# A change to a kernel

A Trainium2 kernel in Tile. Each change is traced through the code before it is run; then its result is given, and at the end why.

## The inputs

From the reference program:

~~~python
D_MODEL = 1024
BATCH = 1
SEQ = 256
DEPTH = 2
CHUNK = 64
N_MEM = 256
HEAD_DIM = 64
MIX_WIDTH = (D_MODEL * 3) // 4
N_MIX_HEADS = MIX_WIDTH // HEAD_DIM
MEM_WIDTH = D_MODEL - MIX_WIDTH
N_MEM_HEADS = MEM_WIDTH // HEAD_DIM
D_FF = 2816
DECAY_LORA = 64
AAA_LORA = 64
GATE_LORA = 128
Q_BLOCK = 128
N_MIXERS = 2
N_RWKV = (DEPTH + 1) // 2
N_SB = DEPTH // 2
ALPHA = (2 * DEPTH) ** 0.25
BETA = (8 * DEPTH) ** -0.25
LN_EPS = 1e-5
LNX_EPS = 64e-5
RWKV_SHIFT = 3 * MIX_WIDTH + DECAY_LORA + AAA_LORA + GATE_LORA
RWKV_IN = RWKV_SHIFT + MEM_WIDTH
SB_IN = 3 * MIX_WIDTH + MEM_WIDTH
kernel_name = "hybrid_rwkv7_stickbreak_macaron_deepnorm"
_drawn_inputs = setup_inputs
def setup_inputs(seed: int = 0) -> dict:
    key = jax.random.key(seed)
    ks = jax.random.split(key, 32)
    f32 = jnp.float32
    d, f, c = D_MODEL, D_FF, MIX_WIDTH
    def nrm(k, shape, scale):
        return jax.random.normal(k, shape, f32) * scale
    return {
        "x": nrm(ks[0], (BATCH, SEQ, d), 1.0),
        "mem": nrm(ks[1], (BATCH, N_MEM, d), 1.0),
        "ffn1_w_gate": nrm(ks[2], (DEPTH, d, f), d ** -0.5),
        "ffn1_w_up": nrm(ks[3], (DEPTH, d, f), d ** -0.5),
        "ffn1_w_down": nrm(ks[4], (DEPTH, f, d), BETA * f ** -0.5),
        "ffn2_w_gate": nrm(ks[5], (DEPTH, d, f), d ** -0.5),
        "ffn2_w_up": nrm(ks[6], (DEPTH, d, f), d ** -0.5),
        "ffn2_w_down": nrm(ks[7], (DEPTH, f, d), BETA * f ** -0.5),
        "ln_g": 1.0 + nrm(ks[8], (DEPTH, 3, d), 0.02),
        "ln_b": nrm(ks[9], (DEPTH, 3, d), 0.02),
        "w_out": nrm(ks[10], (DEPTH, d, d), BETA * d ** -0.5),
        "w_mem_kv": nrm(ks[11], (d, 2 * MEM_WIDTH), d ** -0.5),
        "rwkv_w_in": nrm(ks[12], (N_RWKV, d, RWKV_IN), d ** -0.5),
        "rwkv_mu": jax.random.uniform(ks[13], (N_RWKV, RWKV_SHIFT), f32),
        "rwkv_w0": jax.random.uniform(ks[14], (N_RWKV, c), f32, -6.0, -1.0),
        "rwkv_w_up": nrm(ks[15], (N_RWKV, DECAY_LORA, c), 0.1 * DECAY_LORA ** -0.5),
        "rwkv_a0": nrm(ks[16], (N_RWKV, c), 0.5),
        "rwkv_a_up": nrm(ks[17], (N_RWKV, AAA_LORA, c), 0.5 * AAA_LORA ** -0.5),
        "rwkv_g_up": nrm(ks[18], (N_RWKV, GATE_LORA, c), GATE_LORA ** -0.5),
        "rwkv_k_k": 1.0 + nrm(ks[19], (N_RWKV, c), 0.1),
        "rwkv_k_a": 1.0 + nrm(ks[20], (N_RWKV, c), 0.1),
        "rwkv_r_k": nrm(ks[21], (N_RWKV, N_MIX_HEADS, HEAD_DIM), 0.1),
        "rwkv_lnx_g": 1.0 + nrm(ks[22], (N_RWKV, c), 0.02),
        "rwkv_lnx_b": nrm(ks[23], (N_RWKV, c), 0.02),
        "sb_w_in": nrm(ks[24], (N_SB, d, SB_IN), d ** -0.5),
    }
def setup_inputs(seed=0):
    import zlib
    import numpy as np
    out = dict(_drawn_inputs(seed))
    spreads = {}
    factors = {'rwkv_w_up': 8.0,
     'rwkv_k_k': 5.52,
     'rwkv_k_a': 3.299,
     'rwkv_lnx_g': 27.489,
     'rwkv_lnx_b': 74.033,
     'mem': 2.807,
     'rwkv_r_k': 4.077}
    for name, (base, spread) in spreads.items():
        noise = np.random.default_rng([zlib.crc32(name.encode()), seed]).standard_normal(out[name].shape)
        drawn = base * np.exp(spread * noise) if base else spread * noise
        out[name] = __import__('jax').numpy.asarray(drawn.astype(out[name].dtype))
    for name, factor in factors.items():
        out[name] = (out[name] * factor).astype(out[name].dtype)
    return out
~~~

## The kernel

This version passes the check below. Parts that the changes do not touch are left out, as marked.

~~~python
import heapq
import math
import random
from contextlib import contextmanager
from itertools import chain
import numpy as np
import concourse.bass as bass
import concourse.tile as tile
from concourse import mybir
from concourse._compat import with_exitstack
F32 = mybir.dt.float32
F32R = mybir.dt.float32r
I32 = mybir.dt.int32
AF = mybir.ActivationFunctionType
ALU = mybir.AluOpType
AX = mybir.AxisListType
PSUM = bass.MemoryType.PSUM
P = 128
D = 1024
KT = D // P
SEQ = 256
NHALF = SEQ // P
DEPTH = 2
C = 64
HD = 64
MIX = 768
NT = MIX // P
NH = MIX // HD
MEMW = 256
NMH = MEMW // HD
DFF = 2816
FC = 256
NFC = DFF // FC
ALPHA = (2 * DEPTH) ** 0.25
LN_EPS = 1e-5
LNX_EPS = 64e-5
SHIFT = 2560
NEG = -1e30
NRAW = 10
NHI = 9
NLO = 9
HEAD = 1
LAGS = ((5, 8), (4, 8))
FIRST = 2
PRE = (0, 3)
RW = dict(p0=0, p1=0, p2=0, p3=0, p4=0, lb=0, sub=14, rb=0.5, kq=1, nat=0.5, dy=4, dt=2, c0=1.0, c1=1, c2=1.5, c3=2, t0=0, t1=10)
SB = dict(z0=3.0, z1=0, ln=2.0, e0=1.0, e1=1.5, o=6.0)
HOLD = (2, 4)
TAIL = (2, 2)
AHEAD = dict(PE=0.0, DVE=200.0, ACT=0.0)
WAIT = 10.7565
SWITCH = 192.08
SHY = 1000.0
BOOST = 18.0075
BESIDE = (True, False)
WHOLE = (((0, 1, 2, 3, 4, 5, 6, 8, 9, 10), (0, 1, 2, 4, 5, 6, 7, 8, 9)), ((), ()))
LINE = 16
MEMTAG = "gu"
PARTED = (1,)
ORDERS = ((0, 1, 2, 3), (3, 0, 1, 2), (3, 0, 1, 2), (3, 0, 1, 2))
BLK = 16
_LEVELS = [16, 32]
def _constants():
    i = np.arange(P)
    c, s = i // C, i % C
    t = np.arange(C)
    cols = {}
    cols["ident"] = np.eye(P)
    tri = np.zeros((P, 2, C + 1))
    for cc in range(2):
        tri[:, cc, :] = (c[:, None] == cc) & (s[:, None] <= np.arange(C + 1)[None, :] - 1)
    cols["tric"] = (-math.exp(-0.5) * tri).reshape(P, -1)
    mqr = np.stack([t[None, :] > s[:, None], t[None, :] >= s[:, None]], 1)
    cols["mqr"] = mqr.reshape(P, -1)
    lv = []
    for b in _LEVELS:
        lv.append((s[:, None] // (2 * b) == t[None, :] // (2 * b)) & (s[:, None] // b % 2 == 1) & (t[None, :] // b % 2 == 0))
    cols["lvl"] = np.stack(lv, 1).reshape(P, -1)
    cols["quad"] = s[:, None] // 32 == np.arange(2)[None, :]
    cols["lane"] = i[:, None] % 32 // BLK == np.arange(2)[None, :]
    cols["tri"] = (i[:, None] >= i[None, :])
    cols["ones"] = np.ones((P, P))
    cols["neg"] = np.where(i[:, None] < i[None, :], 0.0, NEG)
    rk = np.zeros((P, NT, NH))
    for j in range(NT):
        for p in range(2):
            rk[p * HD:(p + 1) * HD, j, 2 * j + p] = 1.0
    cols["hsel"] = rk.reshape(P, -1)
    where, off, arrs = {}, 0, []
    for n, a in cols.items():
        a = np.asarray(a, dtype=np.float32).reshape(P, -1)
        where[n] = (off, off + a.shape[1])
        off += a.shape[1]
        arrs.append(a)
    return np.ascontiguousarray(np.concatenate(arrs, 1)), where
_CONST, _WHERE = _constants()
class Op:
    __slots__ = ("i", "eng", "calls", "took", "lag", "after", "opens", "closes", "pri", "func", "port", "left", "ready",
                 "end", "users", "kb", "turns", "mode", "share", "spent", "fine", "parts", "round", "places", "ways")
class Engine_:
    def __init__(self, plan, name, real):
        self.plan, self.name, self.real = plan, name, real
    def __getattr__(self, method):
        return lambda *a, **k: self.plan.add(self.name, getattr(self.real, method), method, a, k)
SETS = (("Exp", "Tanh"), ("Sigmoid", "Tanh"), ("Ln",), ("Silu", "Tanh"))
LINK = 45.0
AGAIN = 32.0
LAND = 3200.0
WINDOW = 3413.0
ROUNDS = 24
SHAKES = (0.0, 100.0, 300.0)
PATIENCE = 8
SEED = 144
TURN = 47040.0
class Plan:
    def __init__(self, nc):
        self.real = nc
        self.ops, self.seen, self.slots, self.tag_of = [], {}, {}, {}
        self.bias, self.groups, self.lead, self.pools, self.size, self.buffer = 0.0, {}, {}, {}, {}, {}
        self.tensor, self.vector, self.scalar, self.gpsimd, self.sync = (
            Engine_(self, n, getattr(nc, r)) for n, r in
            (("PE", "tensor"), ("DVE", "vector"), ("ACT", "scalar"), ("POOL", "gpsimd"), ("SP", "sync")))
        self.index, self.bundle = {}, None
    @contextmanager
    def together(self):
        self.bundle = []
        yield
        o, self.bundle = self.bundle[0], None
        self.close(o)
    def close(self, o):
        o.turns = [j for j, real in o.after.items() if not real]
        o.after = list(o.after)
        if o.eng != "PE":
            return
        free, t, work = {}, 0.0, 0.0
        for took, places, share in o.parts:
            t = max([t] + [free.get(x, 0.0) for x in places])
            free.update((x, t + took) for x in places)
            work += took * share
        o.took = max(free.values())
        o.share = min(1.0, work / o.took)
    def slot(self, pool, shape, dtype, tag, name, bufs):
        handle = bass.PSumTensorHandle if pool.name == "ps" else bass.SBTensorHandle
        tile = handle(name, list(shape), dtype)[:]
        key = pool.name, tag
        self.tag_of[name] = key
        self.pools[key] = pool
        self.slots[key] = max(bufs, self.slots.get(key, 0))
        self.size[key] = max(-(-int(np.prod(shape[1:])) // LINE) * LINE, self.size.get(key, 0))
        return tile
    def region(self, ap):
        step = ap.ap[0][0]
        p0, f0 = divmod(ap.offset, step) if step else (0, ap.offset)
        dims = tuple((s, n) for s, n in ap.ap[1:] if n > 1 and s)
        key = (f0, dims)
        if key not in self.index:
            idx = np.array([f0])
            for s, n in dims:
                idx = (idx[:, None] + s * np.arange(n)[None, :]).ravel()
            self.index[key] = idx
        return p0 // 32, (p0 + ap.ap[0][1] - 1) // 32 + 1, self.index[key]
    def add(self, eng, fn, method, a, k, either=False):
        if self.bundle and eng == "PE":
            o = self.bundle[0]
# ... lines 165 to 181 left out
    def copy(self, dst, src, scale=None):
        k = {} if scale is None else dict(scale=scale)
        o = self.add("ACT", self.real.scalar.activation, "activation", (dst, src, AF.Copy), k, True)
        act = o.calls, o.took, o.lag, o.port
        if scale is None:
            call = self.real.vector.tensor_copy, (dst, src), {}
        else:
            call = self.real.vector.tensor_scalar, (dst, src, scale, None, ALU.mult), {}
        o.eng = "DVE"
        ptr = [(scale, False)] if isinstance(scale, bass.AP) else []
        self.price(o, "tensor_scalar", [(dst, True), (src, False)] + ptr, *call[1:])
        o.ways = dict(ACT=act, DVE=([call], o.took, o.lag, o.port))
        self.take(o, "ACT")
        return o
    @staticmethod
    def take(o, eng):
        o.eng = eng
        o.calls, o.took, o.lag, o.port = o.ways[eng]
    def touch(self, o, x, w):
# ... lines 201 to 209 left out
        if not st["ops"] and name in self.tag_of:
            key = self.tag_of[name]
            self.in_turn((key, key[0] in ("tmp", "ps") and self.bias < 0.0), o)
        elif st["ops"] and name in self.tag_of and st["ops"][0] != o.i:
            dep.setdefault(st["ops"][0], False)
        if not st["ops"] or st["ops"][-1] != o.i:
            st["ops"].append(o.i)
# ... lines 217 to 251 left out
        else:
            st["reads"].append((o.i, q0, q1, idx))
    def in_turn(self, key, o):
        g = self.groups.setdefault(key, [])
        if not g or g[-1] != o.i:
            g.append(o.i)
    def price(self, o, method, aps, a, k):
        free = lambda x: int(np.prod([n for _, n in x.ap[1:]])) if len(x.ap) > 1 else 1
        sb = lambda x: x.space != PSUM
        o.func, o.port, o.kb = None, False, 0.0
        outs = [x for x, w in aps if w]
        ins = [x for x, w in aps if not w]
# ... lines 264 to 311 left out
    def order(self, given=()):
# ... lines 313 to 342 left out
        def offer(o):
            for e in o.ways or (o.eng,):
                avail[e].append(o)
# ... lines 346 to 349 left out
        def earliest(o):
            t = o.ready
            for key, n in o.places:
                f = free[key]
                if len(f) < n:
                    return None
                t = max(t, f[0][0] if n == 1 else sorted(f)[n - 1][0])
            return t
        while done < len(ops):
# ... lines 359 to 382 left out
            def rank(x):
                t, o = x
                p = o.pri + (t - t_e) * WAIT
                if e == "ACT" and o.func and o.func not in SETS[table]:
                    p += SWITCH
                if e == "PE" and o.mode != mode and mode != (False, False):
                    p += TURN
                return p
# ... lines 391 to 526 left out
    def issue(self, tc):
        order = self.improve()
        real, kind = {}, {}
        def at(x):
            if not isinstance(x, bass.AP) or x.tensor.name not in self.tag_of:
                return x
            key = self.tag_of[x.tensor.name]
            t = real[key, self.buffer[x.tensor.name]]
            width, own = self.size[key], int(np.prod(x.tensor.shape[1:]))
            p0, f0 = divmod(x.offset, own)
            y = bass.AP(t.tensor, p0 * width + f0, [[width, x.ap[0][1]]] + [list(d) for d in x.ap[1:]])
            return y if x.dtype == t.dtype else y.bitcast(x.dtype)
        with tc.manual_schedule():
            for _, _, o in order:
                for x in (x for _, a, k in o.calls for x in chain(a, k.values())):
                    if isinstance(x, bass.AP) and x.tensor.name in o.opens:
                        key = self.tag_of[x.tensor.name]
                        place = key, self.buffer[x.tensor.name]
                        if kind.get(place) != x.tensor.dtype:
                            kind[place] = x.tensor.dtype
                            real[place] = self.pools[key].tile([P, self.size[key]], x.tensor.dtype, bufs=1,
# ... lines 548 to 551 left out
def kernel_body(ctx, tc, const, x, mem, f1g, f1u, f1d, f2g, f2u, f2d, ln_g, ln_b, w_out, w_mem_kv,
                      rw_in, r_mu, r_w0, r_wup, r_a0, r_aup, r_gup, r_kk, r_ka, r_rk, r_lng, r_lnb, sb_in, out):
    nc = Plan(tc.nc)
    pool = lambda name, **k: ctx.enter_context(tc.tile_pool(name=name, bufs=1, **k))
    cp, wp, xp, mp, tp_, psp = (pool("const"), pool("w"), pool("x"), pool("mix"), pool("tmp"), pool("ps", space=PSUM))
    uid = [0]
    def nm(s):
        uid[0] += 1
        return f"{s}_{uid[0]}"
    def new(pool, shape, dtype, tag, name, bufs=1):
        return nc.slot(pool, shape, dtype, tag, nm(name), bufs)
    def ps(tag):
        return new(psp, [P, 512], F32, tag, "ps", 2)
    cst = cp.tile([P, _CONST.shape[1]], F32, tag="cst", name="cst")
    nc.in_turn("load", nc.sync.dma_start(cst[:, :P], const[:, :P]))
    K_ = lambda n: cst[:, _WHERE[n][0]:_WHERE[n][1]]
    ident = K_("ident")
# ... lines 569 to 571 left out
    def bc(ap, axis, shape):
        return ap.unsqueeze(axis).to_broadcast(shape)
    def half_sl(hf):
        return slice(hf * P, (hf + 1) * P)
    def piece(shape, *srcs):
        n = int(np.prod(shape))
# ... lines 578 to 581 left out
        m = shape[-1] // len(srcs)
        made = [nc.sync.dma_start(v(raw)[..., i * m:(i + 1) * m], src) for i, src in enumerate(srcs)]
        for o in made:
            nc.in_turn("load", o)
        first = nc.scalar.activation(hi, raw, AF.Copy)
        nc.in_turn("hi", first)
        made.append(nc.vector.tensor_sub(lo, raw, hi.bitcast(F32)))
        nc.in_turn("lo", made[-1])
        nc.lead.update((o.i, first.i) for o in made + [first])
        return v(hi), v(lo)
    def cols_pieces(w, c0, n, order=None):
        wv = w.rearrange("(k p) c -> p k c", p=P)
        m = D // n
        res = []
        for i in order or range(KT // m):
            h, l = piece((m, n), wv[:, i * m:(i + 1) * m, c0:c0 + n])
            res += [(i * m + j, h[:, j], l[:, j]) for j in range(m)]
        return res
    def mm3(o, sh, sl, wh, wl, start, stop):
        with nc.together():
            nc.tensor.matmul(o, sh, wh, start=start, stop=False)
            nc.tensor.matmul(o, sh, wl, start=False, stop=False)
            nc.tensor.matmul(o, sl, wh, start=False, stop=stop)
    def cols_mm(o, xT, pieces):
        for i, (k, h, l) in enumerate(pieces):
            mm3(o, xT[0][:, k], xT[1][:, k], h, l, i == 0, i == KT - 1)
            yield
    def split_T(src_ps, dst, j0, n):
        hi, lo = dst
        sp = src_ps[:, :n * P].rearrange("p (k t) -> p k t", t=P)
        nc.scalar.activation(hi[:, j0:j0 + n], sp, AF.Copy)
        nc.vector.tensor_sub(lo[:, j0:j0 + n], sp, hi[:, j0:j0 + n].bitcast(F32))
    def to_T(src, dst, j0, n):
        for g in range(0, n, 4):
            m = min(4, n - g)
            pt = ps("tp")
            with nc.together():
                for i in range(m):
                    nc.tensor.transpose(pt[:, i * P:(i + 1) * P], src[:, (g + i) * P:(g + i + 1) * P], ident)
            split_T(pt, dst, j0 + g, m)
    xTt = [xp.tile([P, KT, SEQ], F32R, tag=n, name=n) for n in ("xTh", "xTl")]
    def half_T(hf):
        return tuple(t[:, :, half_sl(hf)] for t in xTt)
    def load_gb(g, b):
        res = []
        for v in (g, b):
            res.append(new(wp, [P, D], F32, "raw", "gb", NRAW))
            nc.in_turn("load", nc.sync.dma_start(res[-1], v.partition_broadcast(P)))
        return res
    def rsqrt(dst, a, n):
        t = new(tp_, [P, NH], F32, "nw", "nw", 2)[:, :n]
        nc.vector.tensor_scalar(dst.bitcast(I32), a.bitcast(I32), -0.5, float(0x5F3759DF - 2 ** 22 - 2 ** 30), ALU.mult, ALU.add)
        for _ in range(3):
            if n == 1:
                nc.vector.scalar_tensor_tensor(t, dst, dst, a, ALU.mult, ALU.mult)
            else:
                nc.vector.tensor_tensor(t, dst, dst, ALU.mult)
                nc.vector.tensor_tensor(t, t, a, ALU.mult)
            nc.vector.scalar_tensor_tensor(dst, t, 1.5, dst, ALU.add, ALU.mult)
    def layer_norm(xt, banks, scale, eps, gb):
# ... lines 642 to 644 left out
        for n in range(2):
            sl = slice(n * 512, (n + 1) * 512)
            nc.vector.scalar_tensor_tensor(xt[:, sl], xt[:, sl], scale, banks[n], ALU.mult, ALU.add)
            nc.vector.bn_stats(st[:, n], xt[:, sl])
# ... lines 649 to 651 left out
        for n in range(2):
            sl = slice(n * 512, (n + 1) * 512)
            nc.vector.scalar_tensor_tensor(xt[:, sl], xt[:, sl], mv[:, 0:1], g[:, sl], ALU.subtract, ALU.mult)
            nc.vector.scalar_tensor_tensor(xt[:, sl], xt[:, sl], mv[:, 2:3], b[:, sl], ALU.mult, ALU.add)
    xs = [None] * NHALF
    xT = [half_T(hf) for hf in range(NHALF)]
    acc = [None] * NHALF
    todo = [0] * NHALF
    def open_acc(hf):
        acc[hf] = [ps(f"acc{hf}"), ps(f"acc{hf}")]
    def turn_x(hf):
        to_T(xs[hf], xT[hf], 0, KT)
    def chain_work(f):
        def g(*a, **k):
            nc.bias -= BOOST
            r = f(*a, **k)
            nc.bias += BOOST
            return r
        return g
    def chain_steps(gen):
        while True:
            nc.bias -= BOOST
            try:
                n = next(gen)
            except StopIteration:
                nc.bias += BOOST
                return
            nc.bias += BOOST
            yield n
    @chain_work
    def norm(hf, scale, eps, gb, last=False):
        layer_norm(xs[hf], acc[hf], scale, eps, gb)
        if last:
            for n in range(2):
                nc.sync.dma_start(out[0, half_sl(hf), n * 512:(n + 1) * 512], xs[hf][:, n * 512:(n + 1) * 512])
        else:
            turn_x(hf)
    def ffn_block(w, c, halves, beside, whole):
        gv, uv, dv = (m.rearrange("(k p) c -> p k c", p=P) for m in w)
        fs = slice(c * FC, (c + 1) * FC)
        gu = [piece((2, 2 * FC), *(v[:, 2 * g:2 * g + 2, fs] for v in (gv, uv))) for g in range(4)]
        if whole:
            dn = [new(wp, [P, D], F32, "raw", "raw", NRAW) for _ in range(2)]
            for q, t in enumerate(dn):
                nc.in_turn("load", nc.sync.dma_start(t, dv[:, 2 * c + q, :]))
        else:
            dn = [piece((D,), dv[:, 2 * c + q, :]) for q in range(2)]
        state = {}
        for hf in halves:
            if todo[hf] == 0:
                open_acc(hf)
                todo[hf] = NFC
            state[hf] = todo[hf] == NFC, todo[hf] == 1
            todo[hf] -= 1
        def down(hf, *h):
            first, last = state[hf]
            for f, n in ((0, 0), (1, 0), (0, 1), (1, 1)) if last else ((0, 0), (0, 1), (1, 0), (1, 1)):
                sl = slice(n * 512, (n + 1) * 512)
                start, stop = first and f == 0, last and f == 1
                if whole:
                    yield nc.tensor.matmul(acc[hf][n], h[0][:, f], dn[f][:, sl], start=start, stop=stop)
                else:
                    yield mm3(acc[hf][n], h[0][:, f], h[1][:, f], dn[f][0][:, sl], dn[f][1][:, sl], start, stop)
        def gated(dst, g, u):
            if beside:
                nc.scalar.activation(dst, g, AF.Tanh, scale=0.5)
                nc.vector.scalar_tensor_tensor(dst, dst, 1.0, g, ALU.add, ALU.mult)
                nc.vector.scalar_tensor_tensor(dst, dst, 0.5, u, ALU.mult, ALU.mult)
            else:
                nc.scalar.activation(dst, g, AF.Silu)
                nc.vector.tensor_tensor(dst, dst, u, ALU.mult)
# ... lines 723 to 729 left out
        for hf in halves:
            hs[hf] = new(tp_, [P, FC], F32, "ta", "h", 2)
            gated(hs[hf], o[hf][:, :FC], o[hf][:, FC:])
        def turn_h():
            res = []
            for hf in halves:
                if whole:
                    hT = new(tp_, [P, 2, P], F32, "tb", "hT", 2)
                    nc.copy(hT, turned(hs[hf], 0, 2))
                    res.append(down(hf, hT))
                else:
                    hT = new(tp_, [P, 2, 2, P], F32R, "tb", "hT", 2)
                    to_T(hs[hf], (hT[:, 0], hT[:, 1]), 0, 2)
                    res.append(down(hf, hT[:, 0], hT[:, 1]))
            return res
        return turn_h
    memKT = cp.tile([P, 2, SEQ], F32, tag="memKT", name="memKT")
    memV = cp.tile([P, 2, MEMW], F32, tag="memV", name="memV")
    def memory_kv():
        rows = [new(wp, [P, D], F32, "raw", "mem", NRAW) for _ in range(NHALF)]
        for hf, mt in enumerate(rows):
            nc.in_turn("load", nc.sync.dma_start(mt, mem[0, half_sl(hf), :]))
        o = [ps("gu") for _ in range(NHALF)]
        for g in range(2):
            mT = [new(wp, [P, D], F32R, t, "mT", n).rearrange("p (s k t) -> p s k t", s=NHALF, t=P) for t, n in (("hi", NHI), ("lo", NLO))]
            for hf, mt in enumerate(rows):
                to_T(mt[:, g * 512:(g + 1) * 512], [t[:, hf] for t in mT], 0, 4)
            for k, h, l in cols_pieces(w_mem_kv, 0, 512, (2 * g, 2 * g + 1)):
                for hf in range(NHALF):
                    mm3(o[hf], mT[0][:, hf, k % 4], mT[1][:, hf, k % 4], h, l, k == 0, k == KT - 1)
                yield
        for hf in range(NHALF):
            mk = new(tp_, [P, MEMW], F32, "ta", "mk", 2)
            nc.copy(mk, o[hf][:, :MEMW])
            nc.copy(memV[:, hf], o[hf][:, MEMW:])
            pt = ps("tp")
            with nc.together():
                for j in range(2):
                    nc.tensor.transpose(pt[:, j * P:(j + 1) * P], mk[:, j * P:(j + 1) * P], ident)
            nc.copy(memKT[:, :, half_sl(hf)], pt[:, :2 * P].rearrange("p (j t) -> p j t", t=P))
    def mem_attention(hf, mqT, tag=None):
        tag = tag or f"acc{hf}"
        rs = new(tp_, [P, 3, NMH], F32, "rs", "rs", 2)
        banks = [ps(tag).rearrange("p (j m) -> p j m", j=2) for p in range(2)]
        rows = [slice(p * HD, (p + 1) * HD) for p in range(2)]
        with nc.together():
            for j in range(2):
                for p, pr in enumerate(rows):
                    nc.tensor.matmul(banks[p][:, j], mqT[pr, j], memKT[pr, j], start=True, stop=True)
        turned_e = []
        for p, scv in enumerate(banks):
            two = slice(2 * p, 2 * p + 2)
            nc.vector.tensor_reduce(rs[:, 0, two], scv, AX.X, ALU.max, negate=True)
            e = new(tp_, [P, 2, SEQ], F32, "ta", "e", 2)
            for j in range(2):
                nc.scalar.activation(e[:, j], scv[:, j], AF.Exp, bias=rs[:, 0, 2 * p + j:2 * p + j + 1],
                                     accum_out=rs[:, 1, 2 * p + j:2 * p + j + 1])
            nc.vector.reciprocal(rs[:, 2, two], rs[:, 1, two])
            for j in range(2):
                nc.copy(e[:, j], e[:, j], rs[:, 2, 2 * p + j:2 * p + j + 1])
            pt = ps("tp")
            with nc.together():
                for j in range(2):
                    for m in range(2):
                        i = 2 * j + m
                        nc.tensor.transpose(pt[:, i * P:(i + 1) * P], e[:, j, m * P:(m + 1) * P], ident)
            turned_e.append(new(tp_, [P, 2, 2, P], F32, "tb", "eT", 2))
            nc.copy(turned_e[-1], pt.rearrange("p (j m t) -> p j m t", j=2, m=2))
        o = ps(tag)
        ov = o[:, :MEMW].rearrange("p (j t) -> p j t", j=2)
        with nc.together():
            for j in range(2):
                for m in range(2):
                    for p, pr in enumerate(rows):
                        h = 2 * j + p
                        nc.tensor.matmul(ov[pr, j], memV[:, m, h * HD:(h + 1) * HD], turned_e[p][:, j, m], start=m == 0, stop=m == 1)
        split_T(o, xT[hf], NT, 2)
    def sl(n, shape=None, dtype=F32):
        return new(mp, shape or [P, MIX], dtype, n, n)
    def project(hf, w, c0, n):
        a = ps("gu")
        run(cols_mm(a[:, :n], xT[hf], cols_pieces(w, c0, n)))
        t = new(tp_, [P, n], F32, "ta", "pn", 2)
        nc.copy(t, a[:, :n])
        return t
    def turned(src, i0, n):
        pt = ps("tp")
        with nc.together():
            for i in range(n):
                nc.tensor.transpose(pt[:, i * P:(i + 1) * P], src[:, (i0 + i) * P:(i0 + i + 1) * P], ident)
        return pt[:, :n * P].rearrange("p (i t) -> p i t", t=P)
    R = {}
    def rwkv_constants():
        vrow = new(tp_, [44, P], F32, "ta", "vrow", 2)
        for r0, n, src in ((0, 20, r_mu), (20, 6, r_a0), (26, 6, r_kk), (32, 6, r_ka)):
            nc.in_turn("load", nc.sync.dma_start(vrow[r0:r0 + n], src[0].rearrange("(a b) -> a b", b=P)))
        nc.in_turn("load", nc.sync.dma_start(vrow[38:44], r_rk[0].rearrange("(a c) b -> a (c b)", c=2)))
        gup = new(cp, [P, MIX], F32, "gup", "gup")
        nc.in_turn("load", nc.sync.dma_start(gup, r_gup[0]))
        vc = cp.tile([P, 44], F32, tag="vc", name="vc")
        pt = ps("tp")
        nc.tensor.transpose(pt[:, :44], vrow, ident[:44, :44])
        nc.copy(vc, pt[:, :44])
        for n, a, b in (("mu", 0, 20), ("a0", 20, 26), ("k_k", 26, 32), ("k_a", 32, 38), ("r_k", 38, 44)):
            R[n] = vc[:, a:b]
        rkb = cp.tile([P, NT, NH], F32, tag="rkb", name="rkb")
        nc.vector.tensor_tensor(rkb, hsel, bc(R["r_k"], 2, [P, NT, NH]), ALU.mult)
        S = new(cp, [P, NT, 2, HD], F32, "S", "S")
        nc.gpsimd.memset(S, 0.0)
        lastc = cp.tile([P, 20], F32, tag="lastc", name="lastc")
        nc.gpsimd.memset(lastc, 0.0)
        R.update(gup=gup, rkb=rkb, S=S, lastc=lastc)
    def rwkv(hf, res):
# ... lines 843 to 845 left out
        wa, w0 = sl("kn"), sl("vn")
        nc.sync.dma_start(w0[0:64], r_wup[0])
        nc.sync.dma_start(w0[64:65], r_w0)
        nc.sync.dma_start(wa[64:128], r_aup[0])
        def shifted(c0, n, dest):
            pn = project(hf, rw_in[0], c0, n)
            nt = min(n, SHIFT - c0) // P
            ch0 = c0 // P
            ptv = turned(pn, 0, n // P)
            pT = new(tp_, [P, 4, P + 1], F32, "tb", "pT", 2)
            came = nc.copy(pT[:, :nt, 1:], ptv[:, :nt])
            nc.vector.tensor_copy(pT[:, :nt, 0], lastc[:, ch0:ch0 + nt]).after.append(came.i)
            if hf < NHALF - 1:
                nc.vector.tensor_copy(lastc[:, ch0:ch0 + nt], pT[:, :nt, P])
            d = pn.rearrange("p (i t) -> p i t", t=P)
# ... lines 861 to 863 left out
            if nt < n // P:
                mq = new(mp, [P, 2, P], F32, "mq", "mq")
                nc.copy(mq, ptv[:, nt:n // P], 0.125)
                return mq
        zl = sl("zl", [P, 2, P])
        mq = shifted(2304, 512, lambda i: zl[:, i])
        yield "p"
        zw = sl("Tt", [P, P])
# ... lines 872 to 903 left out
        yield "p0"
        pc = new(mp, [P, NT, 2], F32, "pc", "pc")
        nc.vector.tensor_copy(pc, e1[:, :, :, C])
        cv4 = lambda t: t.rearrange("p j (c t) -> p j c t", c=2)
# ... lines 908 to 929 left out
        with nc.together():
            for j in range(NT):
                for p, c in ((0, 0), (1, 1), (1, 0), (0, 1)):
                    cs = slice(c * C, (c + 1) * C)
                    nc.tensor.matmul(b_[c][p * HD:(p + 1) * HD, j], rn[cs, 1, 2 * j + p:2 * j + p + 1].to_broadcast([C, HD]),
                                     ident[cs, cs], start=True, stop=True)
        for c in range(2):
            cs = slice(c * C, (c + 1) * C)
            for dst in (qr[:, :, 0, cs], bt[:, :, cs]):
                nc.vector.tensor_mul(dst, dst, b_[c])
# ... lines 940 to 952 left out
        for j in range(NT):
            nc.tensor.matmul(b_[:, :NH], rk[:, j], R["rkb"][:, j], start=j == 0, stop=j == NT - 1)
        bon = new(mp, [P, NH], F32, "bo", "bo")
        nc.vector.tensor_copy(bon, b_[:, :NH])
        yield "p4"
        shifted(1792, 512, lambda i: zv[:, 2 + i])
        if hf == 0:
            res.append(mq)
        else:
            mem_attention(hf, mq)
        def nat(src, dst):
            for j0, n in ((0, 4), (4, 2)):
                pt = ps("tp")
                with nc.together():
                    for i in range(n):
                        nc.tensor.transpose(pt[:, i * P:(i + 1) * P], src[:, j0 + i], ident)
                nc.copy(dst[:, j0 * P:(j0 + n) * P], pt[:, :n * P])
# ... lines 970 to 973 left out
        V = hv(v)
# ... lines 975 to 978 left out
        RB = hv(sl("RB"))
        Sk = sl("Sk", [P, NH, 2, C])
        L = hv(sl("L"))
        k5 = Sk.rearrange("q (j p) x d -> q j p x d", p=2)
        tg = iter([ac, "tp"] * 40)
        def narrow(a, b):
            banks = [ps(next(tg))[:, :384].rearrange("q (j t) -> q j t", j=NT) for _ in range(2)]
            with nc.together():
                for j in range(NT):
                    for p, c in ((0, 0), (1, 1), (1, 0), (0, 1)):
                        pr, cs = slice(p * HD, (p + 1) * HD), slice(c * C, (c + 1) * C)
                        nc.tensor.matmul(banks[p][cs, j], a(pr, j, cs), b(pr, j, cs), start=True, stop=True)
            yield from enumerate(banks)
# ... lines 992 to 1010 left out
        nc.vector.transpose(X, Dd)
        X3 = v4(X, False)
        nc.copy(Lb, X3[:, :, 0:BLK], lane[:, 0:1])
        nc.vector.scalar_tensor_tensor(Lb, X3[:, :, BLK:], lane[:, 1:2], Lb, ALU.mult, ALU.add)
# ... lines 1015 to 1027 left out
        w8 = tmp[:, :hb8 * hb8].rearrange("p (i j) -> p i j", i=hb8)
        lo8, hi8 = slice(0, hb8), slice(hb8, BLK)
        nc.vector.tensor_tensor(terms, bc(Lb[:, lo8, hi8].rearrange("p k i -> p i k"), 2, cube),
                                bc(Tn[:, lo8, lo8].rearrange("p k j -> p j k"), 1, cube), ALU.mult)
# ... lines 1032 to 1036 left out
        for x, view in enumerate(("p i j -> p j i", "p i j -> p i j")):
            xv = v4(Xs[x], False)
            nc.copy(xv[:, :, 0:BLK], Tn.rearrange(view), lane[:, 0:1])
            nc.copy(xv[:, :, BLK:], Tn.rearrange(view), lane[:, 1:2])
        def put_back(x, scratch, dst):
            nc.vector.transpose(scratch, x)
            sv = v4(scratch, True)[:, :, :, :NH]
            for b in range(2):
                src = sv[:, :, b].rearrange("p s h -> p h s")
                nc.copy(dst[:, :, BLK * b:BLK * b + BLK], src, quad[:, 0:1])
                nc.copy(dst[:, :, 32 + BLK * b:32 + BLK * b + BLK], src, quad[:, 1:2])
# ... lines 1048 to 1050 left out
        for g in range(2):
            js = slice(3 * g, 3 * g + 3)
            banks = [ps(next(tg))[:, :384].rearrange("q (i x t) -> q i x t", i=3, x=2) for _ in range(2)]
            with nc.together():
                for i in range(3):
                    for p, c in ((0, 0), (1, 1), (1, 0), (0, 1)):
                        pr, cs = slice(p * HD, (p + 1) * HD), slice(c * C, (c + 1) * C)
                        nc.tensor.matmul(banks[p][cs, i], kt[pr, 3 * g + i, cs], qr[pr, 3 * g + i, :, cs], start=True, stop=True)
            for p, sv in enumerate(banks):
# ... lines 1060 to 1066 left out
        T = hv(sl("T"))
# ... lines 1068 to 1071 left out
        for l in range(len(_LEVELS)):
# ... lines 1073 to 1075 left out
            def product(a, b, g, tag):
                sv = ps(tag)[:, :384].rearrange("q (i t) -> q i t", i=6)
                with nc.together():
                    for i in range(6):
                        for c in range(2):
                            cs = slice(c * C, (c + 1) * C)
                            nc.tensor.matmul(sv[cs, i], a[cs, 6 * g + i], b[cs, 6 * g + i], start=True, stop=True)
                return sv
            for g in range(2):
                gs = slice(6 * g, 6 * g + 6)
                tag = (ac, "tp")[g]
                y = product(Lm, Tt, g, tag)
                nc.copy(Y[:, gs], y)
                yield "dy"
            for g in range(2):
                gs = slice(6 * g, 6 * g + 6)
                tag = (ac, "tp")[g]
                if not lastl:
# ... lines 1094 to 1103 left out
        lb = hv(sl("lb"))
        nc.sync.dma_start(lb, r_lnb[0].partition_broadcast(P).rearrange("p (h d) -> p h d", d=HD))
        nc.vector.tensor_tensor(lb, lb, hb, ALU.add)
        nc.vector.tensor_tensor(lb, lb, hv(gate), ALU.mult)
        lg = hv(sl("T"))
        nc.sync.dma_start(lg, r_lng[0].partition_broadcast(P).rearrange("p (h d) -> p h d", d=HD))
        nc.vector.tensor_tensor(lg, lg, hv(gate), ALU.mult)
        X, U, o = hv(sl("L")), hv(sl("Lm")), hv(sl("Y"))
        six = lambda tag: [ps(tag)[:, :384].rearrange("q (i t) -> q i t", i=6) for _ in range(2)]
        both = [slice(c * C, (c + 1) * C) for c in range(2)]
        xb, Ov = six("tp"), six(ac)
        with nc.together():
            for i in range(NH):
                for cs in both:
                    nc.tensor.matmul(xb[i // 6][cs, i % 6], Sk[cs, i, 0], V[cs, i], start=i % 6 == 0, stop=i % 6 == 5)
        nc.copy(X[:, 0:6], xb[0])
        nc.copy(X[:, 6:12], xb[1])
        with nc.together():
            for i in range(NH):
                for cs in both:
                    nc.tensor.matmul(Ov[i // 6][cs, i % 6], Sk[cs, i, 1], V[cs, i], start=i % 6 == 0, stop=False)
        yield "c0"
        for c, cs in enumerate(both):
            first = hf == 0 and c == 0
            if not first:
                xs = six("tp")
                with nc.together():
                    for j in range(NT):
                        for p in range(2):
                            pr = slice(p * HD, (p + 1) * HD)
                            nc.tensor.matmul(xs[p][cs, j], qr[pr, j, 0, cs], S[pr, j, p], start=True, stop=True)
                for p in range(2):
                    nc.vector.tensor_tensor(par(X)[cs, :, p], par(X)[cs, :, p], xs[p][cs], ALU.add)
            yield "c1"
            ub = six("tp")
            with nc.together():
                for i in range(NH):
                    nc.tensor.matmul(ub[i // 6][cs, i % 6], Tt[cs, i], X[cs, i], start=True, stop=True)
                    if c == 1:
                        nc.tensor.matmul(Ov[i // 6][both[0], i % 6], RB[both[0], i], U[both[0], i], start=False, stop=i % 6 == 5)
            nc.copy(U[cs, 0:6], ub[0][cs], -1.0)
            nc.copy(U[cs, 6:12], ub[1][cs], -1.0)
            if not first:
                with nc.together():
                    for j in range(NT):
                        nc.tensor.matmul(Ov[j // 3][cs, 2 * (j % 3):2 * (j % 3) + 2].rearrange("q h d -> q (h d)"), qr[:, j, 1, cs],
                                         S[:, j].rearrange("p a d -> p (a d)"), start=False, stop=False)
            yield "c2"
            if not (hf == NHALF - 1 and c == 1):
                for g in range(2):
                    sb = ps("tp")
                    for a, b in ((kn, V), (bn, U)):
                        with nc.together():
                            for i in range(6):
                                pr = slice(i % 2 * HD, (i % 2 + 1) * HD)
                                h = 6 * g + i
                                nc.tensor.matmul(sb[pr, i // 2 * HD:(i // 2 + 1) * HD], a[cs, h * HD:(h + 1) * HD], b[cs, h],
                                                 start=a is kn and i < 2, stop=a is bn and i >= 4)
                    for p in range(2):
                        pr = slice(p * HD, (p + 1) * HD)
                        st = S[pr, 3 * g:3 * g + 3, p]
                        nc.vector.tensor_tensor(st, st, sb[pr, :3 * HD].rearrange("q (i d) -> q i d", i=3), ALU.add)
                        nc.vector.tensor_tensor(st, st, bc(pc[pr, 3 * g:3 * g + 3, c], 2, [HD, 3, HD]), ALU.mult)
                    yield "c3"
        with nc.together():
            for i in range(NH):
                nc.tensor.matmul(Ov[i // 6][both[1], i % 6], RB[both[1], i], U[both[1], i], start=False, stop=i % 6 == 5)
        hs = new(tp_, [P, 2, NH], F32, "hs", "hs", 2)
        sqo = hv(sl("L"))
        for g in range(2):
            gs = slice(6 * g, 6 * g + 6)
            nc.scalar.activation(sqo[:, gs], Ov[g], AF.Square)
            nc.vector.tensor_tensor(o[:, gs], Ov[g], lg[:, gs], ALU.mult)
            nc.vector.tensor_reduce(hs[:, 0, gs], sqo[:, gs], AX.X, ALU.add)
        nc.vector.tensor_scalar(hs[:, 0], hs[:, 0], -0.5 / HD, -0.5 * LNX_EPS, ALU.mult, ALU.add)
        yield "t0"
        rsqrt(hs[:, 1], hs[:, 0], NH)
        for g in range(2):
            gs = slice(6 * g, 6 * g + 6)
            nc.vector.tensor_tensor(o[:, gs], o[:, gs], bc(hs[:, 1, gs], 2, [P, 6, HD]), ALU.mult)
            nc.vector.tensor_tensor(o[:, gs], o[:, gs], lb[:, gs], ALU.add)
        yield "t1"
        res.append(o.rearrange("p h d -> p (h d)"))
    B = {}
    def stick(hf, res):
        ac = f"acc{hf}"
        qT = sl("bn", [P, NT, P])
        if hf == 0:
            kT = new(cp, [P, NT, P], F32, "S", "kT0")
            V = new(cp, [P, MIX], F32, "gup", "V0")
        else:
            kT, V = sl("kn", [P, NT, P]), sl("vn")
        B[hf] = kT, V
        t = project(hf, sb_in[0], 2048, 512)
        nc.copy(V[:, 512:768], t[:, 0:256])
        mq = new(mp, [P, 2, P], F32, "mq", "mq")
        nc.copy(mq, turned(t, 2, 2), 0.125)
        yield "p"
        t = project(hf, sb_in[0], 0, 512)
        nc.copy(qT[:, 0:4], turned(t, 0, 4), 0.125)
        yield "p"
        t = project(hf, sb_in[0], 512, 512)
        tv = turned(t, 0, 4)
        nc.copy(qT[:, 4:6], tv[:, 0:2], 0.125)
        nc.copy(kT[:, 0:2], tv[:, 2:4])
        yield "p"
        t = project(hf, sb_in[0], 1024, 512)
        nc.copy(kT[:, 2:6], turned(t, 0, 4))
        yield "p"
        t = project(hf, sb_in[0], 1536, 512)
        nc.copy(V[:, 0:512], t)
        yield "p"
        mem_attention(hf, mq)
        zs, sps, parts, first, logs = {}, {}, {}, [], []
        tri = {F32: (K_("tri"), K_("ones"))}
        if hf in PARTED:
            t = new(cp, [P, 2, P], F32R, "tri", "tri")
            nc.copy(t, cst[:, _WHERE["tri"][0]:_WHERE["ones"][1]].rearrange("p (a b) -> p a b", a=2))
            tri[F32R] = t[:, 0], t[:, 1]
        v3 = lambda t: t.rearrange("q (i t) -> q i t", i=3)
        for si, ts in enumerate(range(hf, -1, -1)):
            zm = zs[ts] = sl("qr" if si == 0 else "Sk", [P, 4, 384])
            sps[ts] = [sl(n, [P, 2, 384]) for n in (("L", "Lm") if si == 0 else ("T", "Tt"))]
            for jg in range(2):
                banks = [ps(ac) for _ in range(2)]
                with nc.together():
                    for i in range(3):
                        for p in range(2):
                            pr, j = slice(p * HD, (p + 1) * HD), 3 * jg + i
                            nc.tensor.matmul(banks[p][:, i * P:(i + 1) * P], B[ts][0][pr, j], qT[pr, j], start=True, stop=True)
                for p, z in enumerate(banks):
                    g = 2 * jg + p
                    if ts == hf:
                        nc.vector.tensor_tensor(v3(zm[:, g]), v3(z[:, :384]), bc(K_("neg"), 1, [P, 3, P]), ALU.add)
                    else:
                        nc.copy(zm[:, g], z[:, :384])
                    yield "z0"
                e, zz = sps[ts][jg], zm[:, 2 * jg:2 * jg + 2]
                nc.scalar.activation(e, zz, AF.Abs)
                first.append(nc.scalar.activation(e, e, AF.Exp, scale=-1.0).i)
                yield "z1"
        for ts in zs:
            for jg in range(2):
                e, zz = sps[ts][jg], zs[ts][:, 2 * jg:2 * jg + 2]
                logs.append(nc.scalar.activation(e, e, AF.Ln, bias=1.0))
                logs[-1].after += first
                nc.vector.scalar_tensor_tensor(e, zz, 0.0, e, ALU.max, ALU.add)
                parts[ts, jg] = (e,)
                if hf in PARTED and ts == hf:
                    parts[ts, jg] = hi, lo = [sl(n, [P, 2, 384], F32R) for n in (("RB", "Y"), ("g", "lb"))[jg]]
                    nc.copy(hi, e)
                    nc.vector.tensor_sub(lo, e, hi.bitcast(F32))
            yield "ln"
        for ts in zs:
            for g in range(4):
                zm = zs[ts][:, g]
                cu = ps("tp")
                sums = [(tri[x.dtype][0], x[:, g % 2]) for x in parts[ts, g // 2]]
                if ts != hf:
                    sums += [(tri[x.dtype][1], x[:, g % 2]) for x in parts[hf, g // 2]]
                with nc.together():
                    for n, (m, x) in enumerate(sums):
                        nc.tensor.matmul(cu[:, :384], m, x, start=n == 0, stop=n == len(sums) - 1)
                nc.vector.tensor_sub(zm, zm, cu[:, :384])
                nc.scalar.activation(zm, zm, AF.Exp).after += [o.i for o in logs]
                yield "e0"
                yield "e1"
        tss = sorted(zs)
        for g in range(2):
            o = ps(ac)
            ov = o[:, :384].rearrange("p (i t) -> p i t", i=3)
            yield "o"
            with nc.together():
                for i in range(3):
                    for ts in tss:
                        for p in range(2):
                            h = 6 * g + 2 * i + p
                            nc.tensor.matmul(ov[p * HD:(p + 1) * HD, i], B[ts][1][:, h * HD:(h + 1) * HD],
                                             zs[ts][:, 2 * g + p, i * P:(i + 1) * P], start=ts == tss[0], stop=ts == tss[-1])
            split_T(o, xT[hf], 3 * g, 3)
        res.append(None)
    def mixed_out(hf, y, w, last=3):
        t = xT[hf]
        if y is not None:
            to_T(y, t, 0, NT)
        open_acc(hf)
        for n in range(2):
            yield from cols_mm(acc[hf][n], t, cols_pieces(w, n * 512, 512, ORDERS[last]))
    def run(*gens):
        for g in gens:
            for _ in g:
                pass
    def alternate(main, fill, steps):
        due = 0.0
        n = next(main, None)
        while n is not None:
            due += steps.get(n, 0)
            while due >= 1.0:
                next(fill, None)
                due -= 1.0
            n = next(main, None)
        run(fill)
    def spread(solo, shared):
        seq = [((i + 0.5) / len(solo[1]), c, [solo[0]]) for i, c in enumerate(solo[1])]
        seq += [((i + 0.49) / len(shared), c, range(NHALF)) for i, c in enumerate(shared)]
        return [(c, h) for _, c, h in sorted(seq, key=lambda t: t[0])]
    def blocks(w, seq, beside=False, whole=()):
        waiting = []
        for c, halves in seq:
            hidden = yield from ffn_block(w, c, halves, beside, c in whole)
            yield from chain(*waiting)
            waiting = hidden()
        yield from chain(*waiting)
    def solo(hf, cs):
        return [(c, [hf]) for c in cs]
    for hf in range(NHALF):
        xs[hf] = xp.tile([P, D], F32, tag=f"x{hf}", name=nm("x"))
        nc.in_turn("load", nc.sync.dma_start(xs[hf], x[0, half_sl(hf), :]))
        turn_x(hf)
    for i in range(DEPTH):
        mixer, steps = ((rwkv, RW), (stick, SB))[i % 2]
        last = i == DEPTH - 1
        lag1, lag2 = LAGS[i]
        w = f1g[i], f1u[i], f1d[i]
        if i == 0:
            seq = spread((0, range(lag1)), range(lag1, NFC))
            run(blocks(w, seq[:2]))
            nc.in_turn("load", nc.sync.dma_start(cst[:, P:], const[:, P:]))
            run(blocks(w, seq[2:4]))
            rwkv_constants()
            gb = ln_g[i, 0], ln_b[i, 0]
            run(blocks(w, seq[4:]))
        else:
            run(blocks(w, solo(0, range(FIRST))))
            gb = ln_g[i, 0], ln_b[i, 0]
            run(blocks(w, spread((0, range(FIRST, lag1)), range(lag1, NFC))))
        norm(0, 2.0 * ALPHA, 4.0 * LN_EPS, gb)
        mixed = []
        run(blocks(w, solo(1, range(HEAD)), BESIDE[0], WHOLE[i][0]))
        alternate(chain_steps(mixer(0, mixed)), blocks(w, solo(1, range(HEAD, lag1)), True, WHOLE[i][0]), steps)
        norm(1, 2.0 * ALPHA, 4.0 * LN_EPS, gb)
        gb = ln_g[i, 1], ln_b[i, 1]
        w = f2g[i], f2u[i], f2d[i]
        second = chain_steps(mixer(1, mixed))
        for _ in range(PRE[i]):
            next(second)
        if i == 0:
            run(memory_kv())
            mem_attention(0, mixed.pop(0), MEMTAG)
        run(chain_steps(mixed_out(0, mixed[0], w_out[i], i)))
        norm(0, ALPHA, LN_EPS, gb)
        alternate(second, blocks(w, solo(0, range(lag2 - HOLD[i])), True, WHOLE[i][1]), steps)
        run(chain_steps(mixed_out(1, mixed[1], w_out[i])), blocks(w, solo(0, range(lag2 - HOLD[i], lag2)), BESIDE[1], WHOLE[i][1]))
        norm(1, ALPHA, LN_EPS, gb)
        gb = ln_g[i, 2], ln_b[i, 2]
        run(blocks(w, spread((1, range(TAIL[i], lag2)), range(lag2, NFC))))
        norm(0, 2.0 * ALPHA, 4.0 * LN_EPS, gb, last)
        run(blocks(w, solo(1, range(TAIL[i]))))
        norm(1, 2.0 * ALPHA, 4.0 * LN_EPS, gb, last)
    nc.issue(tc)
_INS = ["x", "mem", "ffn1_w_gate", "ffn1_w_up", "ffn1_w_down", "ffn2_w_gate", "ffn2_w_up", "ffn2_w_down",
        "ln_g", "ln_b", "w_out", "w_mem_kv", "rwkv_w_in", "rwkv_mu", "rwkv_w0", "rwkv_w_up", "rwkv_a0",
        "rwkv_a_up", "rwkv_g_up", "rwkv_k_k", "rwkv_k_a", "rwkv_r_k", "rwkv_lnx_g", "rwkv_lnx_b", "sb_w_in"]
def kernel(**inputs):
    import concourse.bacc as _bacc
    from concourse.bass_utils import run_bass_kernel_spmd as _run
    nc = _bacc.Bacc("TRN2", target_bir_lowering=False, num_devices=1)
    arrays, args = {"in_const_dram": _CONST}, []
    args.append(nc.dram_tensor("in_const_dram", _CONST.shape, F32, kind="ExternalInput").ap())
    for name in _INS:
        a = np.ascontiguousarray(inputs[name])
        arrays[f"in_{name}_dram"] = a
        args.append(nc.dram_tensor(f"in_{name}_dram", a.shape, mybir.dt.from_np(a.dtype), kind="ExternalInput").ap())
    args.append(nc.dram_tensor("out_0_dram", (1, SEQ, D), F32, kind="ExternalOutput").ap())
    with tile.TileContext(nc) as tc:
        kernel_body(tc, *args)
    r = _run(nc, [arrays], core_ids=[0])
    return r.results[0]["out_0_dram"]
~~~

## The check

Each version is built for the chip and then run in the instruction-level simulator with its race detector on. The run must end, and the outputs must be finite and agree with the reference within bounds. A version can fail by a data race, a semaphore race, a deadlock, NaN or inf, wrong values, a read of memory that it has not written, or a refusal by the build. The simulator fills memory that was never written with NaN and refuses most reads of bytes that still belong to an earlier tile. Tile gives a tile its slot at its first write; tiles of one tag take their slots in the order in which the code first writes them, while other ready work may be reordered; a deadlock over slots is found when the kernel is built.

## Change 1, to the kernel above

~~~diff
--- before.py
+++ after.py
@@ -57,6 +57,9 @@
 LINE = 16
 MEMTAG = "gu"
 PARTED = (1,)
+LATE = False
+XPARTS = 2
+XLATE = 1
 ORDERS = ((0, 1, 2, 3), (3, 0, 1, 2), (3, 0, 1, 2), (3, 0, 1, 2))
 BLK = 16
 _LEVELS = [16, 32]
@@ -1194,11 +1197,6 @@
         else:
             kT, V = sl("kn", [P, NT, P]), sl("vn")
         B[hf] = kT, V
-        t = project(hf, sb_in[0], 2048, 512)
-        nc.copy(V[:, 512:768], t[:, 0:256])
-        mq = new(mp, [P, 2, P], F32, "mq", "mq")
-        nc.copy(mq, turned(t, 2, 2), 0.125)
-        yield "p"
         t = project(hf, sb_in[0], 0, 512)
         nc.copy(qT[:, 0:4], turned(t, 0, 4), 0.125)
         yield "p"
@@ -1210,10 +1208,6 @@
         t = project(hf, sb_in[0], 1024, 512)
         nc.copy(kT[:, 2:6], turned(t, 0, 4))
         yield "p"
-        t = project(hf, sb_in[0], 1536, 512)
-        nc.copy(V[:, 0:512], t)
-        yield "p"
-        mem_attention(hf, mq)
         zs, sps, parts, first, logs = {}, {}, {}, [], []
         tri = {F32: (K_("tri"), K_("ones"))}
         if hf in PARTED:
@@ -1242,6 +1236,16 @@
                 nc.scalar.activation(e, zz, AF.Abs)
                 first.append(nc.scalar.activation(e, e, AF.Exp, scale=-1.0).i)
                 yield "z1"
+        t = project(hf, sb_in[0], 2048, 512)
+        nc.copy(V[:, 512:768], t[:, 0:256])
+        mq = new(mp, [P, 2, P], F32, "mq", "mq")
+        nc.copy(mq, turned(t, 2, 2), 0.125)
+        yield "p"
+        t = project(hf, sb_in[0], 1536, 512)
+        nc.copy(V[:, 0:512], t)
+        yield "p"
+        if not LATE:
+            mem_attention(hf, mq)
         for ts in zs:
             for jg in range(2):
                 e, zz = sps[ts][jg], zs[ts][:, 2 * jg:2 * jg + 2]
@@ -1269,6 +1273,8 @@
                 yield "e0"
                 yield "e1"
         tss = sorted(zs)
+        if LATE:
+            mem_attention(hf, mq)
         for g in range(2):
             o = ps(ac)
             ov = o[:, :384].rearrange("p (i t) -> p i t", i=3)
@@ -1316,23 +1322,28 @@
         yield from chain(*waiting)
     def solo(hf, cs):
         return [(c, [hf]) for c in cs]
-    for hf in range(NHALF):
+    def load_x(hf):
         xs[hf] = xp.tile([P, D], F32, tag=f"x{hf}", name=nm("x"))
-        nc.in_turn("load", nc.sync.dma_start(xs[hf], x[0, half_sl(hf), :]))
+        for n in range(XPARTS):
+            sl = slice(n * D // XPARTS, (n + 1) * D // XPARTS)
+            nc.in_turn("load", nc.sync.dma_start(xs[hf][:, sl], x[0, half_sl(hf), sl]))
         turn_x(hf)
+    load_x(0)
     for i in range(DEPTH):
         mixer, steps = ((rwkv, RW), (stick, SB))[i % 2]
         last = i == DEPTH - 1
         lag1, lag2 = LAGS[i]
         w = f1g[i], f1u[i], f1d[i]
         if i == 0:
-            seq = spread((0, range(lag1)), range(lag1, NFC))
-            run(blocks(w, seq[:2]))
+            seq = spread((0, range(XLATE, lag1)), range(lag1, NFC))
+            run(blocks(w, solo(0, range(XLATE))))
+            load_x(1)
+            run(blocks(w, seq[:2 - XLATE]))
             nc.in_turn("load", nc.sync.dma_start(cst[:, P:], const[:, P:]))
-            run(blocks(w, seq[2:4]))
+            run(blocks(w, seq[2 - XLATE:4 - XLATE]))
             rwkv_constants()
             gb = ln_g[i, 0], ln_b[i, 0]
-            run(blocks(w, seq[4:]))
+            run(blocks(w, seq[4 - XLATE:]))
         else:
             run(blocks(w, solo(0, range(FIRST))))
             gb = ln_g[i, 0], ln_b[i, 0]
~~~

### Trace

**1. Inventory.**
- Hunk 1 adds the constants `LATE = False`, `XPARTS = 2`, `XLATE = 1`.
- Hunks 2 and 3 remove from the front of `stick` the projections at columns 2048 (V[:, 512:768] and mq) and 1536 (V[:, 0:512]), and the `mem_attention` call. Tags: gu, hi, lo, raw, ta, tp, tb, rs, acc{hf}, mq, and V's slot (gup or vn).
- Hunk 4 puts the three after the score loop.
- Hunk 5 adds a dead `LATE` call.
- Hunk 6 makes `load_x`, with two column DMAs per half; only half 0 is loaded at the start.
- Hunk 7 runs FFN block 0 alone on half 0, then `load_x(1)`, then shifts the `seq` slices.

**2. Names in `load_x`.** Does `sl = slice(...)` damage the helper `sl(n, shape, dtype)`? The assignment sits inside the nested function `load_x`, so it is local there. `rwkv` and `stick` still see the helper. `x`, `xp`, `xs` and `turn_x` are closure names bound earlier in the enclosing function. Closed by `def load_x(hf):`.

**3. The split load.** For n=0 the slice is 0:512, for n=1 it is 512:1024. Destination and source are both [128, 512] F32. `to_T(xs[hf], xT[hf], 0, KT)` takes g=0 (columns 0:512) and g=4 (columns 512:1024), so each bundle of four transposes reads exactly one DMA's bytes. All 1024 columns are written before `layer_norm` reads `xt`. Each tile x0, x1 is still created once. `ident` reads `cst[:, :P]`, whose load precedes in the "load" turn. Both halves of the dependency are recorded through `touch`, partly left out, by regions. No byte is unwritten.

**4. Does any block read xT[1] before it exists?** `solo(0, range(1))` is [(0,[0])], so block 0 opens acc0 only and multiplies `xT[0]`. Then `load_x(1)` writes the half-1 columns of xTh and xTl. The next list is `spread((0, range(1,5)), range(5,11))`. Solo keys are 0.125, 0.375, 0.625, 0.875; shared keys are 0.49/6 = 0.082, 0.248, 0.415, 0.582, 0.748, 0.915. The order is 5 (both), 1, 6, 2, 7, 8 or 3 by key (0.582 before 0.625, so 7 then 3), 8, 4, 9... checking: 0.082 5; 0.125 1; 0.248 6; 0.375 2; 0.415 7; 0.582 8; 0.625 3; 0.748 9; 0.875 4; 0.915 10. The first-written guess in the middle is corrected by this list. Block 5, the first to need half 1, is traced after `load_x(1)`.

**5. Slices and accumulation counts.** The slices are `seq[:1]`, `seq[1:3]`, `seq[3:]`: ten entries, none lost or repeated. Half 0: block 0, solo 1 to 4, shared 5 to 10, eleven in all, equal to `NFC`. `todo[0]` goes 11 to 0, with start on block 0 and stop on block 10. Half 1: shared 5 to 10, six, then `range(HEAD)` gives 0 and `range(1,5)` gives 1 to 4, eleven in all. Its start falls on block 5 and its stop on block 4. The extra `run(blocks(...))` boundary only flushes `waiting` earlier. The accumulating start and stop flags stay matched, as the Trainium skill's PSUM page requires of the first matmul of a group.

**6. Load order.** Could the "load" turn lock? The x1 DMAs come after block 0's loads and write tile x1, which has no earlier owner. Block 0's raw slots empty through its own hi and lo work, which does not depend on half 1. Nothing in block 0 awaits x1. The constant tail `cst[:, P:]` still precedes `rwkv_constants`, which reads `hsel`. Closed.

**7. Does the moved memory attention spoil the projections' input?** `mem_attention` ends with `split_T(o, xT[hf], NT, 2)`, overwriting k = 6, 7 of xT[hf]. `project` reads all eight k. New order: columns 0, 512, 1024, score loop, 2048, 1536, then `mem_attention`. All five projections come first. The final `split_T(o, xT[hf], 3 * g, 3)` covers k = 0 to 5 afterwards, and `mixed_out` reads all eight later. Every k is refreshed.

**8. V and mq before their reads.** Of the projected tiles, the score loop reads `B[ts][0]` (kT) and `qT` only. qT: 0:4 then 4:6; kT: 0:2 then 2:6, all before the loop. V columns 512:768 and 0:512 are written before the `o` loop, the only reader of `B[ts][1]`. For hf=1, `B[0][1]` was finished by `stick(0)`, which `alternate` exhausts first. mq is written by `nc.copy(mq, turned(t, 2, 2), 0.125)` before `mem_attention(hf, mq)`. No unwritten read appears.

**9. PRE[1] = 3.** Three `next(second)` calls now stop after the 1024 projection, not halfway through q and k. The score loop then starts inside `alternate`, after `mixed_out(0)` and `norm(0)`. `stick(1)` uses acc1, while the fill is half 0 on acc0. acc1's FFN sums were consumed by the first `norm(1)`, traced before. No accumulator is shared.

**10. Slots and a possible cycle.** acc{hf} has two banks. Each score group takes two and empties them by the mask add or copy; then `mem_attention` takes two, then one for `o`, then the `o` loop takes its own. All are in code order in one chain. The projections now trace amid fill, sharing gu, hi and lo.

The fill may hold two old dn pieces, four gate/up pieces and two new dn pieces: eight of nine hi slots. One slot still lets a projection move, one piece at a time. Each project's pieces are contiguous in the "hi" turn, since `project` runs without yielding, and its bank is emptied by `nc.copy(t, a[:, :n])`. "p" adds no fill, because `SB` has no such key. The fill waits on no chain result, only on slots that chain work gives back. ta: `t` and `e` are released by copies and transposes needing tp, tb and the slots of `qT`, `kT`, `V` and `mq`; tb's eT pair is consumed by `o`, and a fill hT by its own `down`. No cycle is visible; `order` and `improve` are partly left out, so their choice is not traced.

**11. Ordering edges on ACT.** `logs[-1].after += first` points to score Exps traced earlier. The memory Exps lie between but carry no edge to logs. `e0` Exps follow logs. All edges run backwards in trace order, so none forms a loop. Switching activation tables costs time; the builder's load placement handles correctness, as the Trainium skill's ScalarE page states.

**12. Slot lifetimes of the late tiles.** V0 takes tag gup and kT0 takes S after `rwkv(1)` has made its last uses. vn and mq get their first stick write later than before, and no other stick tile uses those tags. mq of hf=0 is dead after `mem_attention(0, mq)` in `stick(0)`, before `stick(1)` writes its own. Shapes and tags are unchanged, so space does not grow.

**13. Legality.** Every moved instruction keeps its operands; the new DMAs are plain F32 HBM to SBUF from SP. With `LATE` false, `mem_attention` runs exactly once per half.

**14. Forecast.** No fault was found. The riskiest access is the overwrite of xT[hf] k = 6, 7; it is closed by `mem_attention(hf, mq)` standing after the 1536 projection. Next is block 5's read of xT[1], closed by `load_x(1)` before `seq[:2 - XLATE]`. The remaining doubt is a slot cycle in the unprinted scheduler lines. A pass is expected.

Verdict before the run: it passes the check (chance of passing: 90 in 100).

### Result

The version passed the check.

## Why change 1 passed

A near version read memory that it had not written, or went out of bounds:

~~~text
RuntimeError: Attempt to read data for sbuf tensor xTh_74 (id: 7) accessed memory that's uninitialized
~~~

From that version to this one:

~~~diff
--- before.py
+++ after.py
@@ -1336,13 +1336,13 @@
         w = f1g[i], f1u[i], f1d[i]
         if i == 0:
-            seq = spread((0, range(lag1)), range(lag1, NFC))
-            run(blocks(w, seq[:XLATE]))
+            seq = spread((0, range(XLATE, lag1)), range(lag1, NFC))
+            run(blocks(w, solo(0, range(XLATE))))
             load_x(1)
-            run(blocks(w, seq[XLATE:2]))
+            run(blocks(w, seq[:2 - XLATE]))
             nc.in_turn("load", nc.sync.dma_start(cst[:, P:], const[:, P:]))
-            run(blocks(w, seq[2:4]))
+            run(blocks(w, seq[2 - XLATE:4 - XLATE]))
             rwkv_constants()
             gb = ln_g[i, 0], ln_b[i, 0]
-            run(blocks(w, seq[4:]))
+            run(blocks(w, seq[4 - XLATE:]))
         else:
             run(blocks(w, solo(0, range(FIRST))))
~~~

The easiest break was half 1's transposed input. `load_x(1)` now comes after the first FFN block, and it is what writes the half-1 columns of `xTh` and `xTl` through `turn_x(hf)`. Any block traced earlier with half 1 in its list reads columns with no writer.

This version keeps that right with `run(blocks(w, solo(0, range(XLATE))))`: before `load_x(1)` it runs block 0 with halves `[0]` only. The remaining list `spread((0, range(XLATE, lag1)), range(lag1, NFC))` begins with block 5 on both halves (key 0.49/6, about 0.082, against 0.125 for block 1), and it is consumed after the load.

The near version ran `seq[:XLATE]` of `spread((0, range(lag1)), range(lag1, NFC))`. There block 0 has key 0.5/5 = 0.1, so block 5 at about 0.082 sorts first. That one entry carries `range(NHALF)`, so half 1 of `xTh` was multiplied before its load. The message names `xTh_74` as uninitialized, which fits; it does not name the reading instruction, so block 5's half-1 matmul is the likely reader.

The deciding rule, that a matmul's read needs an earlier write, comes from the check and the message.

On a chip. No chip run of this version is shown, and a pass in the simulator leaves that open.

The trace in hindsight. The forecast was right. Step 4 decided it: it lists the keys and puts block 5, the first to need half 1, after `load_x(1)`; step 5's counts recount correctly (eleven blocks per half).

Step 1 is false in "Hunk 7 runs FFN block 0 alone": the diff has six hunks, and the `load_x` and `seq` edits are both in the sixth.

Step 10 rested in part on the left-out `order` and `improve`. The pass settles its open doubt about a slot cycle for this build. Step 7's order of `project` before `mem_attention` holds in the printed code; no run shows what the reverse order would give.

To carry over. When a load is deferred past work taken from a sorted or interleaved list, compute the sort keys and check which entries the prefix really contains, and whether each one reads only data already written.
